# Transformer forward pass: latent attention, pooling mixer and two routed expert layers

A Trainium2 kernel in Tile, and a series of changes to it. Each change is traced through the code, then its result is given.

The kernel runs latent-attention projections, causal attention with row maxima, an output projection, a first expert layer, a banded pooling layer, a second expert layer and a closing normalization, passing results between stages through DRAM tiles such as `X1`, `X3` and `Y`. Most stages are Python generators over 128-row token tiles that `run_slots` interleaves, so loads, matmuls, vector work and stores of neighbouring tiles overlap. `Router` turns logits into slot tables, and `Moe.main` gathers token rows by index, multiplies them with expert weights held in the rotating pools `wp` and `wx`, and scatters rows to `Y`. Choices that find no slot are handled afterwards by `overflow`, a loop with a run-time trip count that loads one `w13` and one `w2` tile from `wp`. Tracked tile accesses and slot releases order the engines and DMA queues.

## The inputs

The reference program's inputs, by name, type and shape:

~~~text
x: float32 [1, 2048, 1024]
positions: int32 [1, 2048]
ln_g: float32 [2, 2, 1024]
ln_b: float32 [2, 2, 1024]
mla_w_in: float32 [1, 1024, 416]
mla_q_norm: float32 [1, 256]
mla_w_uq: float32 [1, 256, 1536]
mla_kv_norm: float32 [1, 128]
mla_w_ukv: float32 [1, 128, 2048]
mla_w_o: float32 [1, 1024, 1024]
pool_w: float32 [1, 4, 256, 256]
pool_b: float32 [1, 1024]
pool_scale: float32 [1, 1024]
moe_w_grp: float32 [2, 1024, 8]
moe_b_grp: float32 [2, 8]
moe_w_exp: float32 [2, 1024, 64]
moe_b_exp: float32 [2, 64]
moe_w1: float32 [2, 64, 1024, 256]
moe_w3: float32 [2, 64, 1024, 256]
moe_w2: float32 [2, 64, 256, 1024]
~~~

## The kernel

This version passes the check below. Parts that the changes do not touch are left out, as marked.

~~~python
import math
from contextlib import ExitStack
import numpy as np
import concourse.bass as bass
import concourse.tile as tile
from concourse import mybir
F32 = mybir.dt.float32
F32R = mybir.dt.float32r
BF16 = mybir.dt.bfloat16
I32 = mybir.dt.int32
U32 = mybir.dt.uint32
AF = mybir.ActivationFunctionType
ALU = mybir.AluOpType
AX = mybir.AxisListType
PSUM = bass.MemoryType.PSUM
DRAM = bass.MemoryType.DRAM
P = 128
S = 2048
D = 1024
NT = S // P
ND = D // P
NE = 64
HP = P // 2
QS = 32
NQ = P // QS
RANKS = 192
AT4, AT3, AT2 = 3, 13, 37
NPRE = 4
FIRST_ORDER_AT = 8
ORDER_AT = 13
WO_AHEAD = {NT - 2: 1, NT - 1: 3}
MIX_AHEAD = {NT - 2: 1, NT - 1: 1}
FETCH_AT = 30
NW = 3
FAR = 8192
NWO = 4
FIRST_AT = 6
LATE = -4
ROPE_AT = 0
MIX_AT = 30
NG = 8
NJ = 8
F = 256
NF = F // P
EMPTY = 1.0e6
H = 16
DN = 64
DR = 32
DV = 64
QL = 256
KL = 128
LAT = QL + KL + DR
DQ = DN + DR
TB = 512
NB = S // TB
SCALE = DQ ** -0.5
REACH = 16
RMS_EPS = 1e-6
LN_EPS = 1e-5
ALPHA = 4 ** 0.25
TWO_PI = 2 * math.pi
PI_LO = 3.1415925
def groups():
# ... lines 64 to 66 left out
    line = [(p, q) for p in range(AT3, AT2) for q in range(3)]
    threes = [line[i:i + NQ] for i in range(0, len(line), NQ)]
    line = [(p, q) for p in range(AT2 + AT4, NE) for q in range(2)]
    twos = [line[i:i + NQ] for i in range(0, len(line), NQ)]
    every = sixes + fours + rests + threes + twos
    n = [0]
    for x in (sixes, fours, rests, threes, twos):
        n.append(n[-1] + len(x))
    big = [[g] for g in range(n[1], n[2])] + [[g, n[2] + g] for g in range(n[1])]
    mid = [[g, g + 1, g + 2] for g in range(n[3], n[4], 3)]
    small = [[g] for g in range(n[4], n[5])]
    work = mid.pop(0)
    for i in range(len(big)):
        for part in (small, big, mid if i % 3 == 1 else []):
            if part:
                work = work + part.pop(0)
    work += [g for part in (mid, small) for x in part for g in x]
    assert sorted(work) == list(range(len(every)))
    return every, work
GROUPS, WORK = groups()
G = len(GROUPS)
LINE = list(dict.fromkeys(p for g in WORK for p, _ in GROUPS[g]))
ENDS = [max(i for i, g in enumerate(WORK) if any(x == p for x, _ in GROUPS[g])) for p in LINE]
def block_runs():
    def steps(x):
        return slice(x[0], x[-1] + 1, x[1] - x[0] if len(x) > 1 else 1)
# ... lines 93 to 106 left out
def make_consts(tc, pool):
    nc = tc.nc
    c = Consts()
    c.ident = pool.tile([P, P], F32, name="ident")
# ... lines 111 to 113 left out
    c.ones = pool.tile([P, P], F32, name="ones")
    nc.gpsimd.memset(c.ones, 1.0)
    c.onesb = pool.tile([P, P], BF16, name="onesb")
    nc.gpsimd.memset(c.onesb, 1.0)
    c.trib = pool.tile([P, P], BF16, name="trib")
    nc.gpsimd.affine_select(c.trib, c.onesb, pattern=[[1, P]], compare_op=ALU.is_gt, fill=0.0,
                            base=0, channel_multiplier=-1)
    c.triinc = pool.tile([P, P], F32, name="triinc")
    numbers = pool.tile([P, RANKS], I32, name="numbers")
    nc.gpsimd.iota(numbers, pattern=[[1, RANKS]], base=0, channel_multiplier=0)
    c.iota = pool.tile([P, RANKS], F32, name="iota")
# ... lines 125 to 127 left out
    c.toki = pool.tile([P, NT], I32, name="toki")
    nc.gpsimd.iota(c.toki, pattern=[[P, NT]], base=1, channel_multiplier=1)
    c.tok1 = pool.tile([P, NT], F32, name="tok1")
    nc.vector.tensor_copy(c.tok1, c.toki)
    c.half = pool.tile([P, 2], F32, name="half")
    nc.vector.tensor_scalar(c.half[:, 0:1], c.tok1[:, 0:1], HP + 0.5, None, op0=ALU.is_lt)
    nc.vector.tensor_scalar(c.half[:, 1:2], c.tok1[:, 0:1], HP + 0.5, None, op0=ALU.is_gt)
    c.row = pool.tile([P, 1], F32, name="row")
    nc.vector.tensor_scalar(c.row, c.half[:, 1:2], float(-HP), -1.0, op0=ALU.mult, op1=ALU.add)
    nc.vector.tensor_tensor(c.row, c.row, c.tok1[:, 0:1], op=ALU.add)
    return c
def run_slots(starts):
    starts = {k: list(v) for k, v in starts.items()}
    active = []
    slot = min(starts)
    while active or any(k >= slot for k in starts):
        active += starts.pop(slot, [])
        for g in list(active):
            try:
                next(g)
            except StopIteration:
                active.remove(g)
        slot += 1
# ... lines 151 to 161 left out
def rsqrt(nc, pool, v):
    e, n = nc.vector, v.shape[1]
    y = pool.tile([P, n], I32, name="rsq_y", bufs=4)
    e.tensor_scalar(y, v.bitcast(I32), -0.5, 1597463007.0, op0=ALU.mult, op1=ALU.add)
    yf = y.bitcast(F32)
    h = pool.tile([P, n], F32, name="rsq_h", bufs=4)
    e.tensor_scalar(h, v, -0.5, None, op0=ALU.mult)
    t = pool.tile([P, n], F32, name="rsq_t", bufs=4)
    for i in range(3):
        if n == 1:
            e.tensor_scalar(t, yf, yf, h, op0=ALU.mult, op1=ALU.mult)
        else:
            e.tensor_tensor(t, yf, yf, op=ALU.mult)
            e.tensor_tensor(t, t, h, op=ALU.mult)
        e.scalar_tensor_tensor(v if i == 2 else yf, t, 1.5, yf, op0=ALU.add, op1=ALU.mult)
def rope_tables(tc, pool, w, positions, freq, cs):
    nc = tc.nc
    g, v = nc.gpsimd, nc.vector
    cos = pool.tile([P, S], F32, name="cos")
    sin = pool.tile([P, S], F32, name="sin")
    nf = DR // 2
    n = S * nf // P
    def stages():
        fr = w.tile([P, 1], F32, name="fr", bufs=1)
        nc.gpsimd.dma_start(fr, freq)
        pi = w.tile([P, n], I32, name="posi", bufs=1)
        nc.gpsimd.dma_start(pi, positions)
        ang = w.tile([P, n], F32, name="ang", bufs=1)
        g.tensor_scalar(ang, pi, fr, 0.0, op0=ALU.mult, op1=ALU.add)
        k = w.tile([P, n], F32, name="turns", bufs=1)
# ... lines 192 to 201 left out
        sc = w.tile([P, 4, n], F32, name="sincos", bufs=1)
# ... lines 203 to 220 left out
SWAP = [(i + DR // 2) % DR for i in range(DR)]
def projections(tc, c, I, QN, QR, K, KR, V, CS, after):
    nc = tc.nc
    with ExitStack() as ctx, ExitStack() as ctxa:
        pa = ctxa.enter_context(tc.tile_pool(name="pj0", bufs=2, reuse_waits="tile"))
        psa = ctxa.enter_context(tc.tile_pool(name="pj_ps0", bufs=2, space=PSUM, reuse_waits="tile"))
        p1 = ctx.enter_context(tc.tile_pool(name="pj1", bufs=1, side="right", reuse_waits="tile"))
        p2 = ctx.enter_context(tc.tile_pool(name="pj2", bufs=2, side="right", reuse_waits="tile"))
        ps = ctx.enter_context(tc.tile_pool(name="pj_ps", bufs=2, side="right", space=PSUM, reuse_waits="tile"))
        xr = {}
        def load_x(t):
            xr[t] = pa.tile([P, ND, 256], F32, name="xr")
# ... lines 233 to 236 left out
        def wtiles(pool, shape, nm):
            return [pool.tile(shape, F32R, name=nm + s, bufs=1) for s in "HL"]
        def wsplit(wt, ap, lo_engine=None, width=1024):
            rows = max(1, width // wt[0].shape[2])
            for i in range(0, wt[0].shape[1], rows):
                ks = slice(i, i + rows)
                for j in range(0, wt[0].shape[2], width):
                    n = min(width, wt[0].shape[2] - j)
                    raw = pa.tile([P, 1024], F32, name="wraw", bufs=4)
# ... lines 246 to 252 left out
        gq = p1.tile([P, 3], F32, name="gq")
# ... lines 254 to 257 left out
        def latents(t):
            b, tt = divmod(t, TB // P)
            if t % 2 == 0 and t > 0:
                yield from load_x(t)
            yield from wait_stages(4)
            xH = pa.tile([P, ND, P], F32R, name="xH")
            xL = pa.tile([P, ND, P], F32R, name="xL")
# ... lines 265 to 269 left out
            pl = psa.tile([P, LAT], F32, name="pl")
# ... lines 271 to 275 left out
            sq = pa.tile([P, QL], F32, name="sq", bufs=1)
            ss = pa.tile([P, 2], F32, name="ss")
# ... lines 278 to 280 left out
            rs = pa.tile([P, 2], F32, name="rs")
# ... lines 282 to 285 left out
            ln = pa.tile([P, LAT], F32, name="ln")
# ... lines 287 to 290 left out
            if tt == 0:
                cc[b] = (p2.tile([P, 3, TB], F32R, name="cH"), p2.tile([P, 3, TB], F32R, name="cL"),
                         p2.tile([DR, TB], F32, name="kr", bufs=1))
            cH, cL, kr = cc[b]
            pc = psa.tile([P, 4, P], F32, name="pc")
# ... lines 296 to 307 left out
        def proj(b, col, w, ks, c0):
            cH, cL, kr = cc[b]
            pt = ps.tile([P, TB], F32, name="pt", bufs=4)
# ... lines 311 to 317 left out
        def store(pt, dst, copy):
            t = p2.tile([P, TB], F32, name="kq", bufs=4)
            copy(t, pt)
            nc.sync.dma_start(dst, t)
        def rope(dst, src, n, tb):
            t1 = p2.tile([P, TB], F32, name="t1")
            t2 = p2.tile([P, TB], F32, name="t2")
# ... lines 325 to 331 left out
        def key_rope(b, tb):
            ky = p2.tile([P, TB], F32, name="qy")
# ... lines 334 to 343 left out
        def query_rope(b, tb, i):
            pt = proj(b, H // 2 + i, wuq, 2, 0)
            yield
            y = p2.tile([P, TB], F32, name="qy")
            yield from rope(y, pt, P, tb)
            nc.sync.dma_start(QR[4 * i:4 * i + 4, :, tb].rearrange("h d t -> (h d) t"), y)
        def value(b, tb, tt):
            cH, cL, kr = cc[b]
            v = p2.tile([P, H * DV], F32, name="v")
            sl = slice(tt * P, (tt + 1) * P)
            pvs = []
            for j in range(2):
                pv = ps.tile([P, TB], F32, name="pt", bufs=4)
# ... lines 357 to 374 left out
        starts = {}
        def at(slot, g):
            starts.setdefault(slot, []).append(g)
        at(0, load_x(0))
# ... lines 379 to 386 left out
        for b in range(NB):
            for i, j in enumerate(jobs(b)):
                at(base + b * per + i, j)
            if b + 1 < NB:
                for i in range(4):
                    at(base + b * per - 11 + 7 * i, latents(4 * b + 4 + i))
        def behind():
            ctxa.close()
            for i, _ in enumerate(after()):
                if i % 2:
                    yield
        at(base + 3 * per + LATE, behind())
        run_slots(starts)
class Router:
    def __init__(self, tc, c, pool, work, psum, psum1, w_grp, b_grp, w_exp, b_exp, tag):
# ... lines 402 to 404 left out
        self.wr = pool.tile([P, ND, NG + NE], F32, name="wr")
        nc.sync.dma_start(self.wr[:, :, 0:NG], w_grp.rearrange("(k p) g -> p k g", p=P))
        nc.sync.dma_start(self.wr[:, :, NG:], w_exp.rearrange("(k p) g -> p k g", p=P))
        self.br = pool.tile([P, NG + NE], F32, name="br")
        nc.scalar.dma_start(self.br[:, 0:NG], b_grp.partition_broadcast(P))
        nc.scalar.dma_start(self.br[:, NG:], b_exp.partition_broadcast(P))
        self.ohsum = pool.tile([P, NE], BF16, name=f"ohsum{tag}")
        nc.gpsimd.memset(self.ohsum, 0.0)
        self.exp_ = pool.tile([P, NT, 2], F32, name=f"rexp{tag}")
        self.pos = pool.tile([P, NT, 2], F32, name=f"rpos{tag}")
        self.val = pool.tile([P, NT, 2, 2], F32, name=f"rval{tag}")
        for k in range(2):
            nc.gpsimd.tensor_scalar(self.val[:, :, k, 0], c.tok1, 1.0, float(k * S), op0=ALU.mult, op1=ALU.add)
        self.ptab = psum1.tile([P, RANKS], F32, name="ptab")
        self.perm = pool.tile([P, 2, NE], F32, name=f"perm{tag}")
        self.order = pool.tile([1, NE], I32, name=f"order{tag}")
        self.first = pool.tile([1, NE], I32, name=f"first{tag}")
        self.mark = pool.tile([P, NE], BF16, name=f"mark{tag}")
        self.known = False
    def tile(self, t, xT):
        nc, c, w = self.nc, self.c, self.work
        pl = self.psum.tile([P, NG + NE], F32, name="plog")
# ... lines 427 to 429 left out
        lg = w.tile([P, NG + NE], F32, name="lg", bufs=3)
        nc.vector.tensor_tensor(lg, pl, self.br, op=ALU.add)
        gm = w.tile([P, 8], F32, name="gm", bufs=4)
        nc.vector.max(gm, lg[:, 0:NG])
        gi = w.tile([P, 8], U32, name="gi", bufs=4)
        nc.vector.max_index(gi, gm, lg[:, 0:NG])
        gf = w.tile([P, 1], F32, name="gf", bufs=4)
        nc.vector.tensor_copy(gf, gi[:, 0:1])
        goh = w.tile([P, NG], F32, name="goh", bufs=4)
        nc.vector.tensor_scalar(goh, c.iota[:, 0:NG], gf, None, op0=ALU.is_equal)
        ngm = w.tile([P, 1], F32, name="ngm", bufs=4)
        nc.vector.tensor_scalar(ngm, gm[:, 0:1], -1.0, None, op0=ALU.mult)
        ge = w.tile([P, NG], F32, name="ge", bufs=4)
        gs = w.tile([P, 1], F32, name="gs", bufs=4)
        nc.scalar.activation(ge, lg[:, 0:NG], AF.Exp, bias=ngm, accum_out=gs)
        yield
        tmp = w.tile([P, NJ, NG], F32, name="esel", bufs=3)
        nc.vector.tensor_tensor(tmp, lg[:, NG:].rearrange("p (g j) -> p j g", g=NG),
                                goh.unsqueeze(1).broadcast_to([P, NJ, NG]), op=ALU.mult)
        es = w.tile([P, NJ], F32, name="es", bufs=4)
        nc.vector.tensor_reduce(es, tmp, axis=AX.X, op=ALU.add)
        em = w.tile([P, 8], F32, name="em", bufs=4)
        nc.vector.max(em, es)
        ei = w.tile([P, 8], U32, name="ei", bufs=4)
# ... lines 454 to 457 left out
        nem = w.tile([P, 1], F32, name="nem", bufs=4)
        nc.vector.tensor_scalar(nem, em[:, 0:1], -1.0, None, op0=ALU.mult)
        pe = w.tile([P, 2], F32, name="pe", bufs=4)
        ps = w.tile([P, 1], F32, name="ps", bufs=4)
        nc.scalar.activation(pe, em[:, 0:2], AF.Exp, bias=nem, accum_out=ps)
        den = w.tile([P, 1], F32, name="den", bufs=4)
        nc.vector.tensor_tensor(den, ps, gs, op=ALU.mult)
        rden = w.tile([P, 1], F32, name="rden", bufs=4)
# ... lines 466 to 468 left out
        oh = w.tile([P, 2, NE], BF16, name="oh", bufs=4)
        for k in range(2):
            nc.vector.tensor_scalar(oh[:, k, :], c.iota[:, 0:NE], ex[:, k:k + 1], None, op0=ALU.is_equal)
        both = w.tile([P, NE], BF16, name="ohb", bufs=4)
        nc.vector.tensor_tensor(both, oh[:, 0, :], oh[:, 1, :], op=ALU.add)
        pr = self.psum.tile([P, NE], F32, name="plog")
# ... lines 475 to 477 left out
        if t in (FIRST_ORDER_AT, ORDER_AT):
            twice = w.tile([P, 2, NE], BF16, name="oh", bufs=4)
# ... lines 480 to 486 left out
        rk = w.tile([P, 2, NE], F32, name="rk", bufs=2)
# ... lines 488 to 490 left out
        for k in range(2):
            ohp = w.tile([P, RANKS], F32, name="ohp", bufs=2)
            nc.vector.tensor_scalar(ohp, c.iota, self.pos[:, t, k:k + 1], None, op0=ALU.is_equal)
            ov = w.tile([P, 2, NE], F32, name="ov", bufs=2)
# ... lines 495 to 498 left out
    def arrange(self, twice, last):
        nc, c, w = self.nc, self.c, self.work
        pk = self.psum.tile([P, NG + NE], F32, name="plog")
        nc.tensor.matmul(pk[:, 0:NE], c.onesb, twice[:, 0, :], start=True, stop=True)
        nc.tensor.matmul(pk[:, NE:NE + 1], twice.rearrange("p v e -> p (v e)"), c.onesb[:, 0:1], start=True, stop=True)
        every = w.tile([P, 2, NE], F32, name="ov", bufs=2)[:, 0]
        nc.vector.scalar_tensor_tensor(every, pk[:, 0:NE], float(NE), c.iota[:, 0:NE], op0=ALU.mult, op1=ALU.add)
        mine = w.tile([P, 1], F32, name="mine", bufs=1)
        nc.vector.scalar_tensor_tensor(mine, pk[:, NE:NE + 1], float(NE), c.row, op0=ALU.mult, op1=ALU.add)
        above = w.tile([P, 2, NE], F32, name="ov", bufs=2)[:, 0]
        nc.vector.tensor_scalar(above, every, mine, None, op0=ALU.is_gt)
        rank = w.tile([P, 1], F32, name="erank", bufs=1)
        nc.vector.tensor_reduce(rank, above, axis=AX.X, op=ALU.add)
        col = rank
        if last:
            col = w.tile([P, 1], F32, name="ecol", bufs=1)
            at = w.tile([P, 1], F32, name="late", bufs=1)
# ... lines 516 to 519 left out
        perm = self.perm if last else w.tile([P, 2, NE], F32, name="ov", bufs=2)
        for v in range(2 if last else 1):
            nc.vector.tensor_scalar(perm[:, v, :], c.iota[:, 0:NE], col, c.half[:, v:v + 1], op0=ALU.is_equal, op1=ALU.mult)
        numbers = w.tile([P, RANKS], F32, name="ohp", bufs=2)[0:NE, 0:P]
        nc.vector.tensor_copy(numbers, c.row[0:NE].broadcast_to([NE, P]))
        po = self.psum.tile([P, NG + NE], F32, name="plog")
# ... lines 526 to 530 left out
        off = w.tile([P, 1], F32, name="late", bufs=1)
        nc.vector.tensor_scalar(off, rank, -1.0, (NE - 1) / 2, op0=ALU.mult, op1=ALU.add)
        near = w.tile([P, 1], F32, name="ecol", bufs=1)
# ... lines 534 to 536 left out
        diag = w.tile([P, RANKS], F32, name="ohp", bufs=2)[0:NE, 0:NE]
        nc.vector.tensor_scalar(diag, c.ident[0:NE, 0:NE], near[0:NE], None, op0=ALU.mult)
        pm = self.psum.tile([P, NG + NE], F32, name="plog")
        nc.tensor.matmul(pm[:, 0:NE], c.ones[0:NE], diag, start=True, stop=True)
        nc.vector.tensor_copy(self.mark, pm[:, 0:NE])
    def finish(self, pool, tag):
        nc, c, w = self.nc, self.c, self.work
        flat = w.tile([P, RANKS], F32, name="ohp", bufs=2)
        nc.vector.tensor_copy(flat, self.ptab)
        pf = self.psum.tile([P, 2, G], F32, name="plog")
        for j, q, places, gs in block_runs():
            nc.tensor.matmul(pf[j * QS:(j + 1) * QS, :, gs], flat[:, q * QS:(q + 1) * QS], self.perm[:, :, places],
                             start=True, stop=True, tile_position=(0, j * QS))
        val = w.tile([P, 2, G], F32, name="fval", bufs=1)
        nc.vector.tensor_copy(val, pf)
        self.isrc, self.idst = slot_rows(nc, w, pool, val[:, 0, :], G, tag)
        self.gate = pool.tile([P, G], F32, name=f"gate{tag}")
        nc.vector.tensor_copy(self.gate, val[:, 1, :])
def slot_rows(nc, w, pool, val, n, tag):
    if val.space != bass.MemoryType.SB:
        v = w.tile([P, n], F32, name="srv", bufs=1)
        nc.vector.tensor_copy(v, val)
        val = v
    em = w.tile([P, n], F32, name="sre", bufs=1)
    nc.vector.tensor_scalar(em, val, 0.5, EMPTY, op0=ALU.is_lt, op1=ALU.mult)
    d = w.tile([P, n], F32, name="srd", bufs=1)
    nc.vector.scalar_tensor_tensor(d, val, -1.0, em, op0=ALU.add, op1=ALU.add)
    hi = w.tile([P, n], F32, name="srh", bufs=1)
    nc.vector.tensor_scalar(hi, d, S - 0.5, float(-S), op0=ALU.is_gt, op1=ALU.mult)
    isrc = pool.tile([P, n], I32, name=f"isrc{tag}")
    nc.vector.tensor_tensor(isrc, d, hi, op=ALU.add)
    idst = pool.tile([P, n], I32, name=f"idst{tag}")
    nc.vector.tensor_copy(idst, d)
    return isrc, idst
class Attention:
    def __init__(self, tc, c, QN, QR, K, KR, V, M, R, OT):
# ... lines 573 to 576 left out
        self.order = [(hp, b) for hp in range(H // 2) for b in range(NB)]
        self.ctx = ExitStack()
        self.maxima_of_all = self.all_maxima()
    def pool(self, name, bufs, **kw):
        return self.ctx.enter_context(self.tc.tile_pool(name=name, bufs=bufs, reuse_waits="tile", **kw))
    def begin(self):
        nc, c = self.nc, self.c
        self.p0 = p0 = self.pool("at0", 1)
        self.pq = self.pool("atq", 2)
        self.psm = self.pool("at_psm", 2, space=PSUM)
        self.maskb = p0.tile([P, P], F32, name="maskb")
        nc.gpsimd.memset(self.maskb, 0.0)
        nc.gpsimd.affine_select(self.maskb, self.maskb, pattern=[[-1, P]], compare_op=ALU.is_ge, fill=-1.0e30,
                                base=0, channel_multiplier=1)
        self.maskt = p0.tile([P, P], F32, name="maskt")
# ... lines 592 to 602 left out
    def new_keys(self, pool, *heads):
        for h in heads:
            self.kt[h] = pool.tile([DQ + 1, 2, S], F32R, name=f"k{h}")
            self.nc.gpsimd.memset(self.kt[h][DQ:DQ + 1, 0].bitcast(F32), 1.0)
    def load_pair(self, hp, b):
        nc = self.nc
        tb = slice(b * TB, (b + 1) * TB)
        self.loaded.add((hp, b))
        if b == 0:
            self.vs[hp] = self.pq.tile([P, NT, P], F32, name="vt")
# ... lines 613 to 622 left out
    def load_queries(self, hp, b):
        nc = self.nc
        tb = slice(b * TB, (b + 1) * TB)
        self.qs[hp, b] = q = self.pq.tile([DQ + 1, 2, 2, TB], F32R, name="q", bufs=4)
# ... lines 627 to 631 left out
    def maxima(self, hp, b):
# ... lines 633 to 635 left out
        mx = self.pq.tile([P, 2, 4, 4], F32, name="mx")
        if b < 3:
            nc.gpsimd.memset(mx, -3.0e38)
        for tt in range(4):
            for j in range(2):
                kh = self.kt[(2 * hp + j) % 4]
                for ch in range(b + 1):
                    n = TB if ch < b else (tt + 1) * P
                    pm = self.psm.tile([P, TB], F32, name="pm", bufs=2)
# ... lines 645 to 651 left out
        mc = self.pq.tile([P, 2, 4], F32, name="mc")
# ... lines 653 to 655 left out
        pt = self.psm.tile([P, TB], F32, name="pm", bufs=2)
        nc.tensor.transpose(pt[:8, :P], mc.rearrange("p j t -> p (j t)"), self.c.ident)
        mr = self.pq.tile([8, P], F32R, name="mr")
# ... lines 659 to 669 left out
    def finish(self, hp, b, po, acc):
        nc = self.nc
        yield
        pl = self.ps.tile([P, TB], F32, name="sc", bufs=4)
# ... lines 674 to 676 left out
        rl = self.p2.tile([P, TB], F32, name="rl", bufs=1)
        o = self.p2.tile([P, TB], F32, name="o", bufs=1)
# ... lines 679 to 682 left out
        else:
# ... lines 684 to 688 left out
            r8 = self.p2.tile([P, 8], F32, name="r8")
# ... lines 690 to 699 left out
        t = self.p2.tile([P, 2, TB], F32R, name="ot")
# ... lines 701 to 704 left out
    def scores(self, hp, b, k):
# ... lines 706 to 711 left out
        pe = self.p2.tile([P, 2, TB], F32, name="pe", bufs=4) if k else self.p2.tile([P, 2, TB], F32, name="acc", bufs=3)
        for j in range(2):
            kk = self.kt[(2 * hp + j) % 4]
            sc = self.ps.tile([P, TB], F32, name="sc", bufs=4)
# ... lines 716 to 722 left out
    def apply(self, hp, b, k, pe, c0):
        nc = self.nc
        if k == 0:
            self.live[hp, b] = self.pso.tile([P, TB], F32, name="po", bufs=2), pe
# ... lines 727 to 736 left out
    def run(self, wo):
        self.load_queries(0, NB - 1)
        self.load_pair(0, NB - 1)
        p1 = self.pool("at1", 1)
        self.p2 = self.pool("at2", 2)
        self.pso = self.pool("at_pso", 2, space=PSUM)
        self.ps = self.pool("at_ps", 2, space=PSUM)
        self.new_keys(p1, 2, 3)
        steps = [(hp, b, k) for hp, b in self.order for k in range(4 * b + 4)]
        pending, active = [], []
        for i, (hp, b, k) in enumerate(steps):
            if i % 40 == 0 and 2 <= i // 40 < 2 + NWO:
                raw = self.p2.tile([P, 2, TB], F32R, name="ot").bitcast(F32)
                wo.fill(i // 40 - 2, raw.rearrange("p a b -> p (a b)"))
            if (hp, b, k) == (H // 2 - 1, NB - 1, FIRST_AT):
                wo.load(wo.first, self.OT, 0)
            if k == 0 and hp + 1 < H // 2:
                self.load_pair(hp + 1, b)
            while (hp, b) not in self.ready:
                next(self.maxima_of_all, None)
            pe, c0 = self.scores(hp, b, k)
            for _ in range(22 * (i + 1) // 10 - 22 * i // 10):
                next(self.maxima_of_all, None)
            for g in list(active):
                if next(g, g) is g:
                    active.remove(g)
            pending.append((hp, b, k, pe, c0))
            if len(pending) > 2:
                for _ in range(2):
                    g = self.apply(*pending.pop(0))
                    if g:
                        active.append(g)
        while pending:
            g = self.apply(*pending.pop(0))
            if g:
                active.append(g)
        for g in active:
            for _ in g:
                pass
        self.ctx.close()
def normalize(nc, w, z, total):
    nm = w.tile([P, 1], F32, name="lnnm", bufs=4)
# ... lines 779 to 783 left out
    sq = w.tile([P, D], BF16, name="lnsq", bufs=1)
    rs = w.tile([P, 1], F32, name="lnrs", bufs=4)
# ... lines 786 to 789 left out
    nb = w.tile([P, 1], F32, name="lnnb", bufs=4)
# ... lines 791 to 793 left out
class Norm:
    def __init__(self, tc, pool, work, g, b, tag, queue=None, tiles=None):
# ... lines 796 to 798 left out
        self.g, self.b = tiles or (pool.tile([P, D], F32, name=f"ln{x}{tag}") for x in "gb")
        queue.dma_start(self.g, g.partition_broadcast(P))
        queue.dma_start(self.b, b.partition_broadcast(P))
    def __call__(self, dst, z, total, engine=None):
        nc = self.nc
        yield from normalize(nc, self.work, z, total)
# ... lines 805 to 808 left out
def transposed(nc, c, ps, work, x, out):
    xT = work.tile([P, ND, P], F32, name="rxT")
    out.append(xT)
    for half in range(2):
        pt = ps.tile([P, 4, P], F32, name="rpt", bufs=2)
# ... lines 814 to 818 left out
class OutWeights:
    def __init__(self, tc, I, pool):
        self.nc, self.w_o = tc.nc, I["w_o"]
        self.parts = [self.pair(pool, k) for k in range(NWO)]
        self.first = pool.tile([P, 2, ND, P], F32R, name="ofirst")
    @staticmethod
    def pair(pool, k):
        return [pool.tile([P, D], F32R, name=f"wo{s}{k}") for s in "HL"]
# ... lines 827 to 832 left out
def output_projection(tc, c, I, wo, OT, X1, rt_pool, prefetch):
    nc = tc.nc
    with ExitStack() as ctx:
        p1 = ctx.enter_context(tc.tile_pool(name="op1", bufs=1, reuse_waits="tile"))
        ps = ctx.enter_context(tc.tile_pool(name="op_ps", bufs=2, space=PSUM, reuse_waits="tile"))
        ps1 = ctx.enter_context(tc.tile_pool(name="op_ps1", bufs=1, space=PSUM, reuse_waits="tile"))
        w = ctx.enter_context(tc.tile_pool(name="op2", bufs=2, reuse_waits="tile"))
        for k in range(NWO, ND):
            wo.parts.append(wo.pair(p1, k))
            wo.fill(k, w.tile([P, D], F32, name="z", bufs=4))
# ... lines 843 to 845 left out
        os = [wo.first, p1.tile([P, 2, ND, P], F32R, name="osecond")]
        def token_tile(t):
            sl = slice(t * P, (t + 1) * P)
            o = os[t % 2]
            if t:
                wo.load(o, OT, t)
            z = w.tile([P, D], F32, name="z", bufs=4)
            loads.append(nc.sync.dma_start(z, I["x"][sl, :]))
            total = w.tile([P, 2], F32, name="total", bufs=4)
            yield
            for half in range(2):
                pz = ps.tile([P, 512], F32, name="pz", bufs=3)
                hs = slice(half * 512, half * 512 + 512)
                n = 0
                for k in range(ND):
                    for a, b in ((0, 0), (1, 0), (0, 1)):
                        nc.tensor.matmul(pz, o[:, a, k, :], wo.parts[k][b][:, hs], start=(n == 0), stop=(n == 3 * ND - 1))
                        n += 1
                yield
                nc.vector.scalar_tensor_tensor(z[:, hs], z[:, hs], ALPHA, pz, op0=ALU.mult, op1=ALU.add,
                                               accum_out=total[:, half:half + 1])
            yield from norm(z, z, total, nc.vector if t == NT - 1 else None)
            nc.scalar.dma_start(X1[sl, :], z)
            yield
            xT = []
            yield from transposed(nc, c, ps1, w, z, xT)
            yield
            yield from rt.tile(t, lambda k: xT[0][:, k, :])
        starts = tile_slots(token_tile, WO_AHEAD)
        starts.setdefault(FETCH_AT, []).append(prefetch(lambda: rt, lambda: loads[-1]))
        run_slots(starts)
        rt.finish(rt_pool, "0")
    return rt
def residual(nc, w, X, Y, sl, out, loads, x=None, bufs=6, engine=None):
    t0 = sl.start
    ya = w.tile([P, D], F32, name="rya", bufs=bufs)
    nc.sync.dma_start(ya, Y[sl, :])
    yb = w.tile([P, D], F32, name="ryb")
    loads.append(nc.sync.dma_start(yb, Y[t0 + S:t0 + S + P, :]))
    if x is None:
        x = w.tile([P, D], F32, name="rx")
        nc.sync.dma_start(x, X[sl, :])
    yield
    (engine or nc.gpsimd).tensor_tensor(ya, ya, yb, op=ALU.add)
    yield
    total = w.tile([P, 1], F32, name="rtotal", bufs=4)
    nc.vector.scalar_tensor_tensor(ya, x, ALPHA, ya, op0=ALU.mult, op1=ALU.add, accum_out=total)
    out += [ya, total]
class PoolMixer:
    def __init__(self, tc, c, I, pool):
        self.tc, self.c, self.I = tc, c, I
        self.band = [pool.tile([P, 4, n], F32, name=f"band{i}") for i, n in enumerate((P, P, REACH))]
        self.pw = pool.tile([P, 4, 2, F], F32, name="pw")
        self.ag = pool.tile([P, D], F32, name="ag")
        self.gcol = pool.tile([P, ND], F32, name="gcol")
        self.cpair = pool.tile([P, D], F32R, name="cpair")
        self.csel = pool.tile([P, P], F32R, name="csel")
    def build(self, row, square):
# ... lines 904 to 908 left out
        for g, win in enumerate((2, 4, 8, 16)):
# ... lines 910 to 918 left out
            nc.vector.tensor_tensor(first, same, cnt, op=ALU.mult)
            nc.vector.tensor_tensor(first, first, c.ident, op=ALU.subtract)
            nc.vector.scalar_tensor_tensor(same, same, 1.0 / win, c.ident, op0=ALU.mult, op1=ALU.subtract)
            nc.gpsimd.memset(before, 1.0 / win)
            nc.gpsimd.affine_select(before, before, pattern=[[-1, REACH]], compare_op=ALU.is_gt, fill=0.0,
# ... lines 924 to 945 left out
def pool_layer(tc, c, I, mixer, X1, Y, X3, rt_pool, prefetch):
    nc = tc.nc
    with ExitStack() as ctx:
        p1 = ctx.enter_context(tc.tile_pool(name="pl1", bufs=1, reuse_waits="tile"))
        ps = ctx.enter_context(tc.tile_pool(name="pl_ps", bufs=2, space=PSUM, reuse_waits="tile"))
        ps1 = ctx.enter_context(tc.tile_pool(name="pl_ps1", bufs=1, space=PSUM, reuse_waits="tile"))
        w = ctx.enter_context(tc.tile_pool(name="pl2", bufs=2, reuse_waits="tile"))
# ... lines 953 to 955 left out
        def token_tile(t):
            sl = slice(t * P, (t + 1) * P)
            z = []
            yield from residual(nc, w, X1, Y, sl, z, loads)
            x2, total = z
            x2s[t] = x2
            yield from normalize(nc, w, x2, total)
            yield
            r = w.tile([P, D], F32, name="pres", bufs=4)
            nc.gpsimd.tensor_tensor(r, x2, ag, op=ALU.mult)
            pp = w.tile([P, ND, P], F32, name="pooled")
            for half in range(2):
                pt = ps1.tile([P, 4, P], F32, name="rpt", bufs=2)
                for j in range(4):
                    k = half * 4 + j
                    ks = slice(k * P, (k + 1) * P)
                    nc.tensor.matmul(pt[:, j, :], x2[:, ks], band[0 if t == 0 else 1][:, k // 2, :],
                                     start=True, stop=t == 0)
                    if t > 0:
                        nc.tensor.matmul(pt[:, j, 0:REACH], x2s[t - 1][:, ks], band[2][:, k // 2, :], start=False, stop=True)
                yield
                nc.scalar.copy(pp[:, half * 4:half * 4 + 4, :], pt)
            total = w.tile([P, 2], F32, name="ptotal", bufs=4)
            yield
            for half in range(2):
                hs = slice(half * 512, half * 512 + 512)
                pz = ps.tile([P, 2, F], F32, name="pz")
                nc.tensor.matmul(pz, csel, cpair[:, hs], start=True, stop=False)
                for i in range(2):
                    g = 2 * half + i
                    for k in range(2):
                        nc.tensor.matmul(pz[:, i, :], pp[:, 2 * g + k, :], pw[:, g, k, :], start=False, stop=(i == 1 and k == 1))
                yield
                nc.vector.scalar_tensor_tensor(r[:, hs], pz.rearrange("p a b -> p (a b)"), 1.0, r[:, hs],
                                               op0=ALU.mult, op1=ALU.add, accum_out=total[:, half:half + 1])
            yield from n2(r, r, total, nc.vector if t == NT - 1 else None)
            nc.scalar.dma_start(X3[sl, :], r)
            yield
            xT = []
            yield from transposed(nc, c, ps1, w, r, xT)
            yield
            yield from rt.tile(t, lambda k: xT[0][:, k, :])
# ... lines 998 to 1009 left out
class Moe:
    def __init__(self, tc, c, X, Y, w1, w3, w2, wpool, tag):
        self.tc, self.nc, self.c = tc, tc.nc, c
        self.X, self.Y = X, Y
# ... lines 1014 to 1019 left out
    def load_up(self, e, pool):
        nc = self.nc
        w13 = pool.tile([P, 2, ND, F], F32, name="w13")
# ... lines 1023 to 1025 left out
    def load_down(self, e, pool):
        w2 = pool.tile([P, NF, D], F32, name="w2")
        self.loaded = self.nc.sync.dma_start(w2.rearrange("p k d -> p (k d)"), self.w2[e].rearrange("(p k) d -> p (k d)", p=P))
        return w2
    def spare(self, name):
        t = self.wpool.tile([P, 2, ND, F] if name == "w13" else [P, NF, D], F32, name=name)
        t = t.rearrange("p a b c -> p (a b c)" if name == "w13" else "p a b -> p (a b)")
        return [t[:, i:i + D] for i in range(0, t.shape[1], D)]
    def gather(self, xg, idx):
        self.last["Pool"] = self.nc.gpsimd.indirect_dma_start(
            out=xg, out_offset=None, in_=self.X, in_offset=bass.IndirectOffsetOnAxis(ap=idx, axis=0),
            bounds_check=S - 1, oob_is_err=False)
        return xg
    def scatter(self, y, idx):
        st = self.nc.gpsimd.indirect_dma_start(
            out=self.Y, out_offset=bass.IndirectOffsetOnAxis(ap=idx, axis=0), in_=y, in_offset=None,
            bounds_check=2 * S - 1, oob_is_err=False)
        for s in self.scat:
            self.tc.declare_no_dep(st.ins, s.ins, reason="every row of the result is written once")
        self.scat.append(st)
# ... lines 1046 to 1059 left out
    def turn(self, xg):
        nc = self.nc
        xT = self.pool.tile([P, ND, P], F32, name="xT", bufs=2)
        x = xg.rearrange("t (p k) -> t k p", k=ND)
        for half in range(2):
            pt = self.psum.tile([P, 4, P], F32, name="pt", bufs=2)
            for j in range(4):
                nc.tensor.transpose(pt[:, j, :], x[:, half * 4 + j, :], self.c.ident)
            (nc.vector.tensor_copy if half else nc.scalar.copy)(xT[:, half * 4:half * 4 + 4], pt)
        return xT
    def up(self, xT, ws, gate):
        nc = self.nc
        ph = self.psum.tile([P, 2, F], F32, name="ph", bufs=2)
        n = P // len(ws)
        for k in range(ND):
            for j, w in enumerate(ws):
                js = slice(j * n, (j + 1) * n)
                nc.tensor.matmul(ph[js], xT[:, k, js], w[:, :, k, :], start=(k == 0), stop=(k == ND - 1), tile_position=(0, j * n))
        sg = self.pool.tile([P, F], F32, name="sg", bufs=1)
        self.last["Act"] = nc.scalar.activation(sg, ph[:, 0, :], AF.Silu)
        h = self.pool.tile([P, F], F32, name="h", bufs=2)
        self.last["DVE"] = nc.vector.scalar_tensor_tensor(h, sg, gate, ph[:, 1, :], op0=ALU.mult, op1=ALU.mult)
        return h
    def turn_h(self, h):
        nc = self.nc
        pt = self.psum.tile([P, NF, P], F32, name="pt2", bufs=1)
        x = h.rearrange("t (p k) -> t k p", k=NF)
        for k in range(NF):
            nc.tensor.transpose(pt[:, k, :], x[:, k, :], self.c.ident)
        hT = self.pool.tile([P, NF, P], F32, name="hT", bufs=2)
        nc.vector.tensor_copy(hT, pt)
        return hT
    def down(self, hT, ws):
        nc = self.nc
        y = self.pool.tile([P, D], F32, name="y", bufs=3)
        n = P // len(ws)
        for half in range(2):
            hs = slice(half * 512, half * 512 + 512)
            py = self.psum.tile([P, 512], F32, name="py", bufs=2)
            for k in range(NF):
                for j, w in enumerate(ws):
                    js = slice(j * n, (j + 1) * n)
                    nc.tensor.matmul(py[js], hT[:, k, js], w[:, k, hs], start=(k == 0), stop=(k == NF - 1), tile_position=(0, j * n))
            (nc.vector.tensor_copy if half else nc.scalar.copy)(y[:, hs], py)
        return y
    def prefetch(self, rt, last):
        while rt() is None or not rt().known:
            yield
        first = (NE - NPRE) // 2
        for i in range(NW):
            with self.tc.issue_after(last().ins):
                e = self.number(rt().first[0:1, first + i:first + i + 1])
                self.up_w[LINE[i]] = self.load_up(e, self.wpool)
                self.down_w[LINE[i]] = self.load_down(e, self.wpool)
            yield from wait_stages(3)
    def main(self, rt, pool, psum, extra, nup, ndown, at, aside):
        self.r, self.pool, self.psum = rt, pool, psum
        self.extra, self.nup, self.ndown = extra, nup, ndown
        nc, r = self.nc, rt
        self.xg = [pool.tile([P, D], F32, name=f"xg{i}", bufs=1) for i in range(3)]
        for t in self.xg:
            nc.gpsimd.memset(t, 0.0)
        def gather(i):
            if i < G:
                self.gather(self.xg[i % 3], r.isrc[:, WORK[i]:WORK[i] + 1])
# ... lines 1125 to 1150 left out
    def counts(self):
        nc, c, r, pool = self.nc, self.c, self.r, self.pool
        def col(name, n=1):
            return pool.tile([NE, n], F32, name=name, bufs=1)
        pc = self.psum.tile([P, 2, F], F32, name="ph", bufs=2)
# ... lines 1156 to 1159 left out
        pc = self.psum.tile([P, 2, F], F32, name="ph", bufs=2)
# ... lines 1161 to 1176 left out
        pcum = self.psum.tile([P, 2, F], F32, name="ph", bufs=2)
# ... lines 1178 to 1191 left out
        pb = self.psum.tile([P, 2, F], F32, name="ph", bufs=2)
# ... lines 1193 to 1195 left out
        self.bl = pool.tile([P, 2, NE], F32, name="bl", bufs=1)
        bl = self.bl
        valid = pool.tile([P, NE], F32, name="valid", bufs=1)
# ... lines 1199 to 1203 left out
        self.total = pool.tile([1, 1], I32, name="total", bufs=1)
        nc.vector.tensor_copy(self.total, pb[0:1, 0, 3 * NE:3 * NE + 1])
        self.jt = pool.tile([P, 1], F32, name="jt", bufs=1)
        nc.vector.memset(self.jt, 0.0)
    def table(self, expert, first, tag):
        nc, c, r, pool = self.nc, self.c, self.r, self.pool
        sel = pool.tile([P, NT * 2], F32, name="sel", bufs=1)
        nc.vector.tensor_scalar(sel, r.exp_.rearrange("p t k -> p (t k)"), expert, None, op0=ALU.is_equal)
        vs = pool.tile([P, NT * 2, 2], F32, name="vs", bufs=1)
        nc.vector.tensor_tensor(vs, r.val.rearrange("p t k v -> p (t k) v"),
                                sel.unsqueeze(2).broadcast_to([P, NT * 2, 2]), op=ALU.mult)
        pr = pool.tile([P, NT * 2], F32, name="prl", bufs=1)
        nc.vector.tensor_scalar(pr, r.pos.rearrange("p t k -> p (t k)"), first, None, op0=ALU.subtract)
        pt = self.psum.tile([P, NF, P], F32, name="pt2", bufs=1)
        for i in range(NT * 2):
            oh = pool.tile([P, P], F32, name="ohv", bufs=2)
            nc.vector.tensor_scalar(oh, c.iota[:, 0:P], pr[:, i:i + 1], None, op0=ALU.is_equal)
            nc.tensor.matmul(pt[:, 0, 0:2], oh, vs[:, i, :], start=(i == 0), stop=(i == NT * 2 - 1))
        g = pool.tile([P, 1], F32, name=f"govf{tag}", bufs=1)
        nc.vector.tensor_copy(g, pt[:, 0, 1:2])
        return (g, *slot_rows(nc, pool, pool, pt[:, 0, 0:1], 1, f"ovf{tag}"))
    def overflow(self):
        nc, tc, c, pool = self.nc, self.tc, self.c, self.pool
        why = "4096 choices leave fewer than 64 blocks without a slot, 69 tokens or more to each"
        n = nc.values_load(self.total, min_val=0, max_val=NE, skip_runtime_bounds_check_because=why)
        with tc.For_i(0, n):
            self.scat = []
            joh = pool.tile([P, NE], F32, name="joh", bufs=1)
            nc.vector.tensor_scalar(joh, c.iota[:, 0:NE], self.jt, None, op0=ALU.is_equal)
            jm = pool.tile([P, 2, NE], F32, name="jm", bufs=1)
            nc.vector.tensor_tensor(jm, self.bl, joh.unsqueeze(1).broadcast_to([P, 2, NE]), op=ALU.mult)
            eb = pool.tile([P, 2], F32, name="eb", bufs=1)
            nc.vector.tensor_reduce(eb, jm, axis=AX.X, op=ALU.add)
            nc.vector.tensor_scalar(self.jt, self.jt, 1.0, None, op0=ALU.add)
            ei = pool.tile([1, 1], I32, name="eit", bufs=1)
            nc.vector.tensor_copy(ei, eb[0:1, 0:1])
            e = self.number(ei)
            w13, w2 = self.load_up(e, self.wpool), self.load_down(e, self.wpool)
            g, isrc, idst = self.table(eb[:, 0:1], eb[:, 1:2], "")
            hT = self.turn_h(self.up(self.turn(self.gather(self.xg[0], isrc)), [w13], g))
            self.scatter(self.down(hT, [w2]), idst)
def program(tc, I, out):
    nc = tc.nc
    with ExitStack() as ctx:
        dp = ctx.enter_context(tc.tile_pool(name="dram", bufs=1, space=DRAM))
        cp = ctx.enter_context(tc.tile_pool(name="consts", bufs=1, reuse_waits="tile"))
        X1 = dp.tile([S, D], F32, name="X1")
        X3 = dp.tile([S, D], F32, name="X3")
        Y = [dp.tile([2 * S, D], F32, name=f"Y{i}") for i in range(2)]
        QN = dp.tile([H, DN, S], F32, name="QN")
        QR = dp.tile([H, DR, S], F32, name="QR")
        K = dp.tile([H, DN, S], F32, name="K")
        KR = dp.tile([DR, S], F32, name="KR")
        CS = dp.tile([4, DR // 2, S], F32, name="CS")
        V = dp.tile([S, H * DV], F32, name="V")
        M = dp.tile([H // 2, NB, 8, P], F32, name="M")
        R = dp.tile([H // 2, NB, 2, 2 * TB], F32, name="R")
        OT = dp.tile([2, H * DV, S], F32, name="OT")
        c = make_consts(tc, cp)
        rp = ctx.enter_context(tc.tile_pool(name="rt", bufs=1, reuse_waits="tile"))
        attn = Attention(tc, c, QN, QR, K, KR, V, M, R, OT)
        projections(tc, c, I, QN, QR, K, KR, V, CS, attn.begin)
        wos = ctx.enter_context(ExitStack())
        wo = OutWeights(tc, I, wos.enter_context(tc.tile_pool(name="wo", bufs=1, side="right", reuse_waits="tile")))
        attn.run(wo)
        wp = ctx.enter_context(tc.tile_pool(name="wp", bufs=3, reuse_waits="tile"))
        moe = [Moe(tc, c, X, Y[i], I["w1"][i], I["w3"][i], I["w2"][i], wp, str(i)) for i, X in enumerate((X1, X3))]
        def experts(i, rt, nup, ndown, at, aside):
            with tc.tile_pool(name="mp", bufs=2, reuse_waits="tile") as mp, tc.tile_pool(name="mps", bufs=2, space=PSUM, reuse_waits="tile") as mps:
                with ExitStack() as ex:
                    xu = ex.enter_context(tc.tile_pool(name="wx", bufs=nup - NW, side="right", reuse_waits="tile"))
                    stages = lambda: aside(lambda: mp.tile([P, D], F32, name="y", bufs=3), lambda: mp.tile([P, P], F32, name="ohv", bufs=2))
                    moe[i].main(rt, mp, mps, xu, nup, ndown, at, stages)
                moe[i].overflow()
        rt = output_projection(tc, c, I, wo, OT, X1, rp, moe[0].prefetch)
        wos.close()
        with ExitStack() as mix:
            pool = mix.enter_context(tc.tile_pool(name="mix", bufs=1, side="right", reuse_waits="tile"))
            mixer = PoolMixer(tc, c, I, pool)
            experts(0, rt, 5, 5, MIX_AT, mixer.build)
            rt = pool_layer(tc, c, I, mixer, X1, Y[0], X3, rp, moe[1].prefetch)
        norms, xs = [], []
        def ending(row, square):
            with tc.issue_after(moe[1].loaded.ins):
                gb = moe[1].spare("w2")
                norms.append(Norm(tc, None, None, I["ln_g"][1, 1], I["ln_b"][1, 1], "11", nc.sync, gb))
                for name in ("w13", "w13", "w2"):
                    for x in moe[1].spare(name):
                        nc.sync.dma_start(x, X3[len(xs) * P:(len(xs) + 1) * P, :])
                        xs.append(x)
            yield
        experts(1, rt, 6, 6, G, ending)
        with tc.tile_pool(name="fin2", bufs=6, reuse_waits="tile") as w:
            norm = norms[0]
            norm.work = w
            def token_tile(t):
                sl = slice(t * P, (t + 1) * P)
                z = []
                yield from residual(nc, w, X3, Y[1], sl, z, [], xs[t] if t < len(xs) else None, 8, nc.vector if t % 2 else None)
                o = w.tile([P, D], F32, name="fo")
                yield from norm(o, *z)
                nc.scalar.dma_start(out[sl, :], o)
            run_slots({t: [token_tile(t)] for t in range(NT)})
def kernel(**inputs):
    import concourse.bacc as bacc
    from concourse.bass_utils import run_bass_kernel_spmd
    a = {k: np.asarray(v) for k, v in inputs.items()}
    w_in = a["mla_w_in"][0]
    w_uq = a["mla_w_uq"][0].reshape(QL, H, DQ)
    w_ukv = a["mla_w_ukv"][0].reshape(KL, H, DN + DV)
    rot = w_uq[:, :, DN:]
    freq = np.power(np.float32(10000.0), -np.arange(0, DR, 2, dtype=np.float32) / np.float32(DR))
    arrays = {
        "xT": a["x"][0].T,
        "x": a["x"][0],
        "positions": np.tile(a["positions"][0].reshape(-1, S * DR // 2 // P), (DR // 2, 1)),
        "invf": np.repeat(freq, P // (DR // 2))[:, None],
        "w_in": w_in,
        "w_uq": np.concatenate([w_uq[:, :, :DN].reshape(QL, -1), rot.reshape(QL, -1)], axis=1),
        "w_ukv": np.concatenate([w_ukv[:, :, :DN].reshape(KL, -1), w_ukv[:, :, DN:].reshape(KL, -1)], axis=1),
        "q_norm": a["mla_q_norm"][0],
        "kv_norm": a["mla_kv_norm"][0],
        "w_o": a["mla_w_o"][0],
        "ln_g": a["ln_g"],
        "ln_b": a["ln_b"],
        "pool_w": a["pool_w"][0],
        "pool_b": a["pool_b"][0],
        "pool_scale": a["pool_scale"][0],
        "w_grp": a["moe_w_grp"],
        "b_grp": a["moe_b_grp"],
        "w_exp": a["moe_w_exp"],
        "b_exp": a["moe_b_exp"],
        "w1": a["moe_w1"],
        "w3": a["moe_w3"],
        "w2": a["moe_w2"],
    }
    arrays = {f"in_{k}_dram": np.ascontiguousarray(v) for k, v in arrays.items()}
    nc = bacc.Bacc("TRN2", target_bir_lowering=False, num_devices=1)
    I = {k[3:-5]: nc.dram_tensor(k, v.shape, mybir.dt.from_np(v.dtype), kind="ExternalInput").ap()
         for k, v in arrays.items()}
    out = nc.dram_tensor("out_0_dram", (S, D), F32, kind="ExternalOutput").ap()
    with tile.TileContext(nc) as tc:
        program(tc, I, out)
    r = run_bass_kernel_spmd(nc, [arrays], core_ids=[0])
    return r.results[0]["out_0_dram"].reshape(1, S, D)
~~~

## The check

Each version is built for the chip and then run in the instruction-level simulator with its race detector on. The run must end, and the outputs must be finite and agree with the reference within bounds. A version can fail by a data race (a PSUM bank conflict among them), a semaphore race, a deadlock, NaN or inf, wrong values, a read of memory that it has not written, or a refusal by the build. The simulator fills memory that was never written with NaN and refuses most reads of bytes that still belong to an earlier tile. Tile gives a tile its slot at its first write; tiles of one tag take their slots in the order in which the code first writes them, while other ready work may be reordered; a deadlock over slots is found when the kernel is built.

## Change 1, to the kernel above

~~~diff
--- before.py
+++ after.py
@@ -882,11 +882,10 @@
     nc.sync.dma_start(ya, Y[sl, :])
     yb = w.tile([P, D], F32, name="ryb")
     loads.append(nc.sync.dma_start(yb, Y[t0 + S:t0 + S + P, :]))
-    if x is None:
-        x = w.tile([P, D], F32, name="rx")
-        nc.sync.dma_start(x, X[sl, :])
+    x = w.tile([P, D], F32, name="rx")
+    nc.sync.dma_start(x, X[sl, :])
     yield
-    (engine or nc.gpsimd).tensor_tensor(ya, ya, yb, op=ALU.add)
+    nc.gpsimd.tensor_tensor(ya, ya, yb, op=ALU.add)
     yield
     total = w.tile([P, 1], F32, name="rtotal", bufs=4)
     nc.vector.scalar_tensor_tensor(ya, x, ALPHA, ya, op0=ALU.mult, op1=ALU.add, accum_out=total)
~~~

The change makes `residual` always load `x` into an `rx` tile from `X` and always add on `nc.gpsimd`, whatever its callers pass for `x` and `engine`. Two things are to be checked: whether `rx`, now taken by all sixteen tiles of the last loop, has slots and room in `fin2`, and whether the `spare` tiles in `xs`, now written without a reader, still leave `overflow` its `w13` and `w2` slots.

`spare` cuts a `w13` tile of 4096 floats per partition into four pieces of `D` and a `w2` tile of 2048 into two, so `ending` puts 4 + 4 + 2 = 10 entries in `xs`. In the kernel above, tiles 10 to 15 of the last loop therefore already passed `None` and used `rx`; `fin2` with `bufs=6` already held six 4 KiB slots for that tag, and its size does not grow.

With sixteen users, tile t waits for the `rx` of tile t-6. That one is last read by its own `scalar_tensor_tensor`, which needs tile t-6's loads, its add and an `rtotal` slot that an earlier tile frees, so no wait points forward. The add on `nc.gpsimd` touches only SBUF tiles, and `X[sl, :]` names the same `X3` rows as `xs[t]`.

`ending` takes two `w13` and two `w2` tiles, of three slots each. The `X3` pieces have no accessor except their loads, so those tiles are released when the loads land. Only `gb` stays held, for the closing norm. `overflow` needs one slot of each tag, and finds both.

Verdict: it passes the check.

Result: the version passed the check.

## Change 2, on top of change 1

~~~diff
--- before.py
+++ after.py
@@ -876,9 +876,9 @@
         run_slots(starts)
         rt.finish(rt_pool, "0")
     return rt
-def residual(nc, w, X, Y, sl, out, loads, x=None, bufs=6, engine=None):
+def residual(nc, w, X, Y, sl, out, loads):
     t0 = sl.start
-    ya = w.tile([P, D], F32, name="rya", bufs=bufs)
+    ya = w.tile([P, D], F32, name="rya", bufs=6)
     nc.sync.dma_start(ya, Y[sl, :])
     yb = w.tile([P, D], F32, name="ryb")
     loads.append(nc.sync.dma_start(yb, Y[t0 + S:t0 + S + P, :]))
@@ -1241,6 +1241,45 @@
             g, isrc, idst = self.table(eb[:, 0:1], eb[:, 1:2], "")
             hT = self.turn_h(self.up(self.turn(self.gather(self.xg[0], isrc)), [w13], g))
             self.scatter(self.down(hT, [w2]), idst)
+def last_norm(tc, c, Y, xs, norm, out):
+    nc = tc.nc
+    with tc.tile_pool(name="fin", bufs=3, reuse_waits="tile") as w, tc.tile_pool(name="fin_ps", bufs=4, space=PSUM, reuse_waits="tile") as ps:
+        def pair(n):
+            t0 = 2 * n * P
+            y = []
+            for k in range(2):
+                y.append(w.tile([P, 2, D], F32, name=f"fy{k}"))
+                nc.sync.dma_start(y[k], Y[k * S + t0:k * S + t0 + 2 * P, :].rearrange("(i p) d -> p i d", p=P))
+            yield
+            sums = []
+            for i in range(2):
+                pz = ps.tile([P, 2, 512], F32, name="fz")
+                sums.append(pz)
+                for half in range(2):
+                    for k in range(2):
+                        nc.tensor.matmul(pz[:, half], c.ident, y[k][:, i, half * 512:half * 512 + 512], start=(k == 0), stop=(k == 1))
+            yield
+            z = y[0]
+            total = w.tile([P, 2], F32, name="ftotal")
+            for i in range(2):
+                nc.vector.scalar_tensor_tensor(z[:, i], xs[2 * n + i], ALPHA, sums[i].rearrange("p a b -> p (a b)"),
+                                               op0=ALU.mult, op1=ALU.add, accum_out=total[:, i:i + 1])
+            nm = w.tile([P, 2], F32, name="fnm")
+            nc.vector.tensor_scalar(nm, total, -1.0 / D, None, op0=ALU.mult)
+            yield
+            o = w.tile([P, 2, D], F32, name="fo")
+            rs = w.tile([P, 2], F32, name="frs")
+            for i in range(2):
+                sq = w.tile([P, D], BF16, name="fsq", bufs=1)
+                nc.scalar.activation(sq, z[:, i], AF.Square, bias=nm[:, i:i + 1], accum_out=rs[:, i:i + 1])
+                nc.vector.scalar_tensor_tensor(o[:, i], z[:, i], nm[:, i:i + 1], norm.g, op0=ALU.add, op1=ALU.mult)
+            yield
+            nc.vector.tensor_scalar(rs, rs, 1.0 / D, LN_EPS, op0=ALU.mult, op1=ALU.add)
+            rsqrt(nc, w, rs)
+            for i in range(2):
+                nc.vector.scalar_tensor_tensor(o[:, i], o[:, i], rs[:, i:i + 1], norm.b, op0=ALU.mult, op1=ALU.add)
+                nc.scalar.dma_start(out[t0 + i * P:t0 + (i + 1) * P, :], o[:, i])
+        run_slots({n: [pair(n)] for n in range(NT // 2)})
 def program(tc, I, out):
     nc = tc.nc
     with ExitStack() as ctx:
@@ -1286,23 +1325,13 @@
             with tc.issue_after(moe[1].loaded.ins):
                 gb = moe[1].spare("w2")
                 norms.append(Norm(tc, None, None, I["ln_g"][1, 1], I["ln_b"][1, 1], "11", nc.sync, gb))
-                for name in ("w13", "w13", "w2"):
+                for name in ("w13", "w13", "w2", "w13", "w2"):
                     for x in moe[1].spare(name):
                         nc.sync.dma_start(x, X3[len(xs) * P:(len(xs) + 1) * P, :])
                         xs.append(x)
             yield
         experts(1, rt, 6, 6, G, ending)
-        with tc.tile_pool(name="fin2", bufs=6, reuse_waits="tile") as w:
-            norm = norms[0]
-            norm.work = w
-            def token_tile(t):
-                sl = slice(t * P, (t + 1) * P)
-                z = []
-                yield from residual(nc, w, X3, Y[1], sl, z, [], xs[t] if t < len(xs) else None, 8, nc.vector if t % 2 else None)
-                o = w.tile([P, D], F32, name="fo")
-                yield from norm(o, *z)
-                nc.scalar.dma_start(out[sl, :], o)
-            run_slots({t: [token_tile(t)] for t in range(NT)})
+        last_norm(tc, c, Y[1], xs, norms[0], out)
 def kernel(**inputs):
     import concourse.bacc as bacc
     from concourse.bass_utils import run_bass_kernel_spmd
~~~

The change replaces the closing loop with `last_norm`, which sums pairs of tiles through identity matmuls, and has `ending` load all sixteen tiles of `X3` into `spare` slots. Two things are to be checked: whether `overflow` can obtain its `w13` and `w2` slots while `xs` and `norm` tiles await `last_norm`, and whether four `fz` tiles fit PSUM with each accumulation group in its own bank.

`ending` takes one `w2` tile for `gb` and then `("w13", "w13", "w2", "w13", "w2")`: three `w13` and three `w2` tiles, from `wp` with `bufs=3`. The three `w13` tiles become `xs[0:4]`, `xs[4:8]` and `xs[10:14]`. Their only reader is the first `scalar_tensor_tensor` of `pair`, in pairs 0 to 3, 5 and 6. `overflow` comes before `last_norm`, and its `tc.For_i(0, n)` body calls `self.load_up(e, self.wpool)`, which needs a fourth `w13`.

The loop waits for a `w13` slot, with 0 of 3 free. Each slot waits for those reads. Each read needs `sums`, made by matmuls from `y`, which is loaded from `Y`. The loop's own `scatter` writes `Y`, so the reads wait for the loop, and the circle is closed. A trip count of zero would not help, because slots are given at build time. `w2` is equally exhausted, but `load_up` is evaluated before `load_down`, so `w13` is met first.

An `fz` tile is 4 KiB, two banks; four fill the eight banks, with `mps` closed and each half in its own bank. PSUM holds, but the kernel cannot be scheduled.

Verdict: it deadlocks.

Result: the version deadlocked.

~~~text
DeadlockException: Deadlock detected!
Tile w13_26002 (needed by I-25978, BassTileLoopBlock from kernel.py::1228) is waiting for a slot of tag 'w13' (without tag= or offset=, a tile's tag is its name) of pool 'wp' (bufs=3); all of that tag's slots are held by w13_25949, w13_25954, w13_25962.
If the tiles on a line above must be live at the same time, raise bufs= for their tag or give some of them another tag.
  line 1373, in kernel: with tile.TileContext(nc) as tc:
~~~

## Change 3, on top of change 1

~~~diff
--- before.py
+++ after.py
@@ -1241,6 +1241,45 @@
             g, isrc, idst = self.table(eb[:, 0:1], eb[:, 1:2], "")
             hT = self.turn_h(self.up(self.turn(self.gather(self.xg[0], isrc)), [w13], g))
             self.scatter(self.down(hT, [w2]), idst)
+def last_norm(tc, c, Y, xs, norm, out):
+    nc = tc.nc
+    with tc.tile_pool(name="fin", bufs=3, reuse_waits="tile") as w, tc.tile_pool(name="fin_ps", bufs=4, space=PSUM, reuse_waits="tile") as ps:
+        def pair(n):
+            t0 = 2 * n * P
+            y = []
+            for k in range(2):
+                y.append(w.tile([P, 2, D], F32, name=f"fy{k}"))
+                nc.sync.dma_start(y[k], Y[k * S + t0:k * S + t0 + 2 * P, :].rearrange("(i p) d -> p i d", p=P))
+            yield
+            sums = []
+            for i in range(2):
+                pz = ps.tile([P, 2, 512], F32, name="fz")
+                sums.append(pz)
+                for half in range(2):
+                    for k in range(2):
+                        nc.tensor.matmul(pz[:, half], c.ident, y[k][:, i, half * 512:half * 512 + 512], start=(k == 0), stop=(k == 1))
+            yield
+            z = y[0]
+            total = w.tile([P, 2], F32, name="ftotal")
+            for i in range(2):
+                nc.vector.scalar_tensor_tensor(z[:, i], xs[2 * n + i], ALPHA, sums[i].rearrange("p a b -> p (a b)"),
+                                               op0=ALU.mult, op1=ALU.add, accum_out=total[:, i:i + 1])
+            nm = w.tile([P, 2], F32, name="fnm")
+            nc.vector.tensor_scalar(nm, total, -1.0 / D, None, op0=ALU.mult)
+            yield
+            o = w.tile([P, 2, D], F32, name="fo")
+            rs = w.tile([P, 2], F32, name="frs")
+            for i in range(2):
+                sq = w.tile([P, D], BF16, name="fsq", bufs=1)
+                nc.scalar.activation(sq, z[:, i], AF.Square, bias=nm[:, i:i + 1], accum_out=rs[:, i:i + 1])
+                nc.vector.scalar_tensor_tensor(o[:, i], z[:, i], nm[:, i:i + 1], norm.g, op0=ALU.add, op1=ALU.mult)
+            yield
+            nc.vector.tensor_scalar(rs, rs, 1.0 / D, LN_EPS, op0=ALU.mult, op1=ALU.add)
+            rsqrt(nc, w, rs)
+            for i in range(2):
+                nc.vector.scalar_tensor_tensor(o[:, i], o[:, i], rs[:, i:i + 1], norm.b, op0=ALU.mult, op1=ALU.add)
+                nc.scalar.dma_start(out[t0 + i * P:t0 + (i + 1) * P, :], o[:, i])
+        run_slots({n: [pair(n)] for n in range(NT // 2)})
 def program(tc, I, out):
     nc = tc.nc
     with ExitStack() as ctx:
@@ -1267,12 +1306,14 @@
         attn.run(wo)
         wp = ctx.enter_context(tc.tile_pool(name="wp", bufs=3, reuse_waits="tile"))
         moe = [Moe(tc, c, X, Y[i], I["w1"][i], I["w3"][i], I["w2"][i], wp, str(i)) for i, X in enumerate((X1, X3))]
-        def experts(i, rt, nup, ndown, at, aside):
+        def experts(i, rt, nup, ndown, at, aside, behind=None):
             with tc.tile_pool(name="mp", bufs=2, reuse_waits="tile") as mp, tc.tile_pool(name="mps", bufs=2, space=PSUM, reuse_waits="tile") as mps:
                 with ExitStack() as ex:
                     xu = ex.enter_context(tc.tile_pool(name="wx", bufs=nup - NW, side="right", reuse_waits="tile"))
                     stages = lambda: aside(lambda: mp.tile([P, D], F32, name="y", bufs=3), lambda: mp.tile([P, P], F32, name="ohv", bufs=2))
                     moe[i].main(rt, mp, mps, xu, nup, ndown, at, stages)
+                if behind:
+                    behind()
                 moe[i].overflow()
         rt = output_projection(tc, c, I, wo, OT, X1, rp, moe[0].prefetch)
         wos.close()
@@ -1291,18 +1332,13 @@
                         nc.sync.dma_start(x, X3[len(xs) * P:(len(xs) + 1) * P, :])
                         xs.append(x)
             yield
-        experts(1, rt, 6, 6, G, ending)
-        with tc.tile_pool(name="fin2", bufs=6, reuse_waits="tile") as w:
-            norm = norms[0]
-            norm.work = w
-            def token_tile(t):
-                sl = slice(t * P, (t + 1) * P)
-                z = []
-                yield from residual(nc, w, X3, Y[1], sl, z, [], xs[t] if t < len(xs) else None, 8, nc.vector if t % 2 else None)
-                o = w.tile([P, D], F32, name="fo")
-                yield from norm(o, *z)
-                nc.scalar.dma_start(out[sl, :], o)
-            run_slots({t: [token_tile(t)] for t in range(NT)})
+        def rest():
+            pool = ctx.enter_context(tc.tile_pool(name="fx", bufs=1, side="right", reuse_waits="tile"))
+            while len(xs) < NT:
+                xs.append(pool.tile([P, D], F32, name=f"fx{len(xs)}"))
+                nc.sync.dma_start(xs[-1], X3[(len(xs) - 1) * P:len(xs) * P, :])
+        experts(1, rt, 6, 6, G, ending, rest)
+        last_norm(tc, c, Y[1], xs, norms[0], out)
 def kernel(**inputs):
     import concourse.bacc as bacc
     from concourse.bass_utils import run_bass_kernel_spmd
~~~

The change replaces the closing loop with `last_norm` and has `rest`, run between `main` and `overflow`, load the tiles of `X3` missing from `xs` into a new pool `fx`. Two things are to be checked: whether `fx`, entered on `ctx` after `wx` closes, holds bytes that no other live tile uses until `last_norm` reads them, and whether four `fz` tiles fit PSUM with each accumulation group in its own bank.

`wx` is entered on `ex`, and that block ends before `if behind:` calls `rest`; `mix` and `wos` are closed too, so `fx` is the only open right-side pool. `ending` left ten entries in `xs`, so `rest` makes `fx10` to `fx15`, six tags of 4 KiB with one slot each. After each append, `X3[(len(xs) - 1) * P:len(xs) * P, :]` names that tile's own rows. `ctx` keeps `fx` open to the end. The printed tiles of `mp`, open beside it during `overflow`, come to about 40 KiB, less than `fin` takes later. During `last_norm`, `fin` needs 24 KiB each for `fy0`, `fy1` and `fo` and 2 KiB for `fsq`; with 72 KiB of `wp` and 24 KiB of `fx` that is 170 KiB plus small tables, under the roughly 208 KiB of the Trainium skill's SBUF page. `xs` and `gb` hold two `w13` and two `w2` slots of three, leaving `overflow` one of each.

An `fz` tile is 2 × 512 floats, 4 KiB or two banks. Four make eight banks, all of PSUM, after `mps` has closed. Each half gets two consecutive matmuls in one bank, so `start=(k == 0)` clears no other group.

Verdict: it passes the check.

Result: the version passed the check.

## Change 4, on top of change 3

~~~diff
--- before.py
+++ after.py
@@ -882,10 +882,11 @@
     nc.sync.dma_start(ya, Y[sl, :])
     yb = w.tile([P, D], F32, name="ryb")
     loads.append(nc.sync.dma_start(yb, Y[t0 + S:t0 + S + P, :]))
-    x = w.tile([P, D], F32, name="rx")
-    nc.sync.dma_start(x, X[sl, :])
+    if x is None:
+        x = w.tile([P, D], F32, name="rx")
+        nc.sync.dma_start(x, X[sl, :])
     yield
-    nc.gpsimd.tensor_tensor(ya, ya, yb, op=ALU.add)
+    (engine or nc.gpsimd).tensor_tensor(ya, ya, yb, op=ALU.add)
     yield
     total = w.tile([P, 1], F32, name="rtotal", bufs=4)
     nc.vector.scalar_tensor_tensor(ya, x, ALPHA, ya, op0=ALU.mult, op1=ALU.add, accum_out=total)
@@ -1306,14 +1307,12 @@
         attn.run(wo)
         wp = ctx.enter_context(tc.tile_pool(name="wp", bufs=3, reuse_waits="tile"))
         moe = [Moe(tc, c, X, Y[i], I["w1"][i], I["w3"][i], I["w2"][i], wp, str(i)) for i, X in enumerate((X1, X3))]
-        def experts(i, rt, nup, ndown, at, aside, behind=None):
+        def experts(i, rt, nup, ndown, at, aside):
             with tc.tile_pool(name="mp", bufs=2, reuse_waits="tile") as mp, tc.tile_pool(name="mps", bufs=2, space=PSUM, reuse_waits="tile") as mps:
                 with ExitStack() as ex:
                     xu = ex.enter_context(tc.tile_pool(name="wx", bufs=nup - NW, side="right", reuse_waits="tile"))
                     stages = lambda: aside(lambda: mp.tile([P, D], F32, name="y", bufs=3), lambda: mp.tile([P, P], F32, name="ohv", bufs=2))
                     moe[i].main(rt, mp, mps, xu, nup, ndown, at, stages)
-                if behind:
-                    behind()
                 moe[i].overflow()
         rt = output_projection(tc, c, I, wo, OT, X1, rp, moe[0].prefetch)
         wos.close()
@@ -1332,13 +1331,18 @@
                         nc.sync.dma_start(x, X3[len(xs) * P:(len(xs) + 1) * P, :])
                         xs.append(x)
             yield
-        def rest():
-            pool = ctx.enter_context(tc.tile_pool(name="fx", bufs=1, side="right", reuse_waits="tile"))
-            while len(xs) < NT:
-                xs.append(pool.tile([P, D], F32, name=f"fx{len(xs)}"))
-                nc.sync.dma_start(xs[-1], X3[(len(xs) - 1) * P:len(xs) * P, :])
-        experts(1, rt, 6, 6, G, ending, rest)
-        last_norm(tc, c, Y[1], xs, norms[0], out)
+        experts(1, rt, 6, 6, G, ending)
+        with tc.tile_pool(name="fin2", bufs=6, reuse_waits="tile") as w:
+            norm = norms[0]
+            norm.work = w
+            def token_tile(t):
+                sl = slice(t * P, (t + 1) * P)
+                z = []
+                yield from residual(nc, w, X3, Y[1], sl, z, [], xs[t] if t < len(xs) else None, 8, nc.vector if t % 2 else None)
+                o = w.tile([P, D], F32, name="fo")
+                yield from norm(o, *z)
+                nc.scalar.dma_start(out[sl, :], o)
+            run_slots({t: [token_tile(t)] for t in range(NT)})
 def kernel(**inputs):
     import concourse.bacc as bacc
     from concourse.bass_utils import run_bass_kernel_spmd
~~~

The change restores the closing `fin2` loop and the optional `x` and `engine` handling in `residual`, removes `rest` and the `behind` parameter, and leaves `last_norm` defined without a caller. Two things are to be checked: whether each `xs[t]` handed to `residual` holds the `X3` rows of tile `t` until it is read, and whether no remaining code needs `behind`, `rest` or `fx`.

Each load in `ending` reads `X3[len(xs) * P:(len(xs) + 1) * P, :]` before its append, so entry t holds the rows of tile t. Two `w13` tiles give four pieces each and one `w2` tile gives two, so t runs from 0 to 9. The reader is the `scalar_tensor_tensor` in `residual`, and each tile keeps its slot until the last of its pieces is read there. That leaves `wp` one of three `w13` slots, and one of three `w2` slots beside `gb` and the `xs` tile. `overflow` loads one of each per body, into slots whose earlier weights are read by matmuls that do not depend on the loop. Tiles 10 to 15 pass `None`, and the restored `if x is None:` loads `rx` for them.

`experts` now has six parameters and its body no longer mentions `behind`; `experts(0, rt, 5, 5, MIX_AT, mixer.build)` and `experts(1, rt, 6, 6, G, ending)` pass six each. `rest`, the only user of `fx`, goes together with the call that received it. `last_norm` is never called, so it opens no pool.

Verdict: it passes the check.

Result: the version passed the check.
